# A change to a kernel

A Trainium2 kernel in raw Bass. Each change is traced through the code before it is run; then its result is given, and at the end why.

## The inputs

From the reference program:

~~~python
D_MODEL = 1024
BATCH = 1
SEQ = 1024
DEPTH = 2
GRID_W = 64
CTX_LEN = 256
HEAD_DIM = 64
BRANCH_W = D_MODEL // 2
MIX_W = 2 * BRANCH_W
NA_HEADS = BRANCH_W // HEAD_DIM
NA_WIN_ROWS = 8
NA_WIN_COLS = 16
GQA_HEADS = BRANCH_W // HEAD_DIM
GQA_KV_HEADS = 2
GQA_GROUP = GQA_HEADS // GQA_KV_HEADS
GQA_KV_W = GQA_KV_HEADS * HEAD_DIM
ROPE_THETA = 10000.0
ROPE_FREQS = HEAD_DIM // 4
Q_BLOCK = 128
RWKV_HEADS = BRANCH_W // HEAD_DIM
DECAY_LORA = 32
ICLR_LORA = 32
HY_WIDTH = BRANCH_W
HY_ORDER = 2
HY_POS_BANDS = 16
HY_POS_DIM = 1 + 2 * HY_POS_BANDS
HY_FILTER_HIDDEN = 64
HY_DECAY_TARGET = 1e-2
HY_FAST_DECAY_PCT = 0.3
HY_SLOW_DECAY_PCT = 1.5
NORM_EPS = 1e-6
RWKV_GN_EPS = 64e-5
N_ATTN_LAYERS = (DEPTH + 1) // 2
N_REC_LAYERS = DEPTH // 2
ATTN_SPLITS = (BRANCH_W, BRANCH_W, BRANCH_W, BRANCH_W, BRANCH_W, GQA_KV_W, GQA_KV_W, BRANCH_W)
ATTN_IN = 6 * BRANCH_W + 2 * GQA_KV_W
RWKV_SHIFT_W = 3 * BRANCH_W + 2 * DECAY_LORA + 2 * ICLR_LORA
DEPTH_2 = 1
CHUNK = 128
def setup_inputs(seed=0):
    out = dict(first_inputs(seed))
    for name, value in second_inputs(seed + 1).items():
        if name != "x":
            out[name + "_2"] = value
    return out
def setup_inputs(seed=0):
    import zlib
    import numpy as np
    out = dict(_drawn_inputs(seed))
    spreads = {}
    factors = {'gqa_q_gain': 6.051,
     'gqa_k_gain': 5.809,
     'rwkv_w_up': 3.58,
     'rwkv_gn_w': 4.69,
     'rwkv_gn_b': 3.771}
    for name, (base, spread) in spreads.items():
        noise = np.random.default_rng([zlib.crc32(name.encode()), seed]).standard_normal(out[name].shape)
        drawn = base * np.exp(spread * noise) if base else spread * noise
        out[name] = jnp.asarray(drawn.astype(out[name].dtype))
    for name, factor in factors.items():
        out[name] = (out[name] * factor).astype(out[name].dtype)
    return out
~~~

## The kernel

This version passes the check below. Parts that the changes do not touch are left out, as marked.

~~~python
from contextlib import ExitStack
import numpy as np
import concourse.bass as bass
from concourse import mybir
F32 = mybir.dt.float32
F32R = mybir.dt.float32r
ACT = mybir.ActivationFunctionType
ALU = mybir.AluOpType
AX = mybir.AxisListType
P = 128
D = 1024
KT = D // P
LAT = 1024
CTX = 256
TOK = LAT + CTX
# ... lines 16 to 18 left out
HEADS = 8
# ... lines 20 to 27 left out
        self.eng, self.sem, self.n = eng, sem, 0
# ... lines 29 to 36 left out
class Stage:
# ... lines 38 to 41 left out
    def sb(self, name, shape, dt=F32, side="left"):
        return self.stack.enter_context(self.nc.sbuf_tensor(f"{self.name}_{name}", shape, dt, side=side))
    def ps(self, name, shape=(P, 512), dt=F32):
        return self.stack.enter_context(self.nc.psum_tensor(f"{self.name}_{name}", list(shape), dt))
# ... lines 46 to 87 left out
        def blocks(v):
            return v.rearrange("p (b t) -> p b t", t=P)
# ... lines 90 to 254 left out
        to = bass.ds(i * 2 * P + p * P, P)
# ... lines 256 to 263 left out
def norm_stage(nc, name, ident, tiles, xT, x_of, y_of=None, gate=None, y_row=None, z_row=None, z_out=None,
               modA=None, modB=None):
# ... lines 266 to 276 left out
        loaded = [st.sem(f"loaded{p}") for p in range(2)]
        row_in = st.sem("row_in")
        z_ready, ss_ready, ms_ready, rt_ready, xn_ready, trans, evac, stored, dve_seq, zz = (st.sem(n) for n in (
            "z_ready", "ss_ready", "ms_ready", "rt_ready", "xn_ready", "trans", "evac", "stored", "dve_seq", "zz"))
# ... lines 281 to 388 left out
        stored = [st.sem(f"stored{r}") for r in range(R)]
# ... lines 390 to 479 left out
        loaded = [st.sem(f"loaded{p}") for p in range(2)]
        gains_in, ss_ready, ms_ready, rt_ready, roped, trans, evac_a, evac_v, stored, dve_seq = (st.sem(n) for n in (
            "gains_in", "ss_ready", "ms_ready", "rt_ready", "roped", "trans", "evac_a", "evac_v", "stored", "dve_seq"))
# ... lines 483 to 565 left out
def attention_stage(nc, name, ident, loops, K, nk, units, loads, NLOAD, kv_shared, o_out, window=None, causal=None):
# ... lines 567 to 570 left out
    with Stage(nc, name) as st:
# ... lines 572 to 594 left out
        loaded = [st.sem(f"loaded{s}") for s in range(2)]
        scored, maxed, probs, trans, turned, summed, normed, stored, dve_seq, bias_ready = (st.sem(n) for n in (
            "scored", "maxed", "probs", "trans", "turned", "summed", "normed", "stored", "dve_seq", "bias_ready"))
# ... lines 598 to 624 left out
        with loop:
            with nc.Block() as block:
# ... lines 627 to 694 left out
                    def turn(w):
                        if w >= 2:
                            act.wait_ge(summed, w - 1)
                        for g, tl in enumerate(groups[w]):
                            n = first[w] + g
                            act.wait_ge(trans, n + 1)
                            nc.scalar.copy(probT[w % 2][:, tl[0]:tl[-1] + 1, :],
                                           pt[n % 3][:, 0:len(tl) * P].rearrange("p (b t) -> p b t", t=P)).then_inc(turned, 1)
# ... lines 703 to 708 left out
                def _(dve):
                    link = Linked(dve, dve_seq)
                    def maximum(w):
# ... lines 712 to 716 left out
                        if window is not None and u["bias"] is not None:
# ... lines 718 to 720 left out
                            src = biased[w % 2]
# ... lines 722 to 812 left out
C = 64
NCH = TOK // C
CCH = CTX // C
# ... lines 816 to 818 left out
        zeroed, stored = st.sem("zeroed"), st.sem("stored")
# ... lines 820 to 829 left out
def rwkv_feature_stage(nc, ap, ident, U2, FE, segments):
    place = [(row0 + i * P, out0 + i * P) for tiles, row0, out0 in segments for i in range(tiles)]
    NT = len(place)
    with Stage(nc, "feat") as st:
# ... lines 834 to 851 left out
        loaded = [st.sem(f"loaded{b}") for b in range(2)]
# ... lines 853 to 856 left out
        with nc.Block() as block:
            @block.sync
            def _(sp):
                def load(n):
                    if n >= 2:
                        sp.wait_ge(shifted, n - 1)
                        sp.wait_ge(summed, n - 1)
                    row = place[n][0]
                    for a in range(3):
                        sp.dma_start(u[n % 2][a][:, :], U2[row + a - 1:row + a - 1 + P, 0:RW]).then_inc(loaded[n % 2], 16)
# ... lines 867 to 907 left out
            def _(act):
                def begin(n):
# ... lines 910 to 914 left out
                    nc.scalar.copy(lora[:, 1, :, 0:32], s[b][:, 1600:1664].rearrange("p (j r) -> p j r", r=32)).then_inc(tanh, 1)
# ... lines 916 to 922 left out
                    nc.scalar.copy(loraT[:, :, :], pz[b][:, 0:2 * P].rearrange("p (a t) -> p a t", a=2)).then_inc(turned, 1)
# ... lines 924 to 946 left out
            def _(pe):
                pe.wait_ge(const_in, 16 * 11)
                pe.wait_ge(zeroed, 3)
                for n in range(NT):
# ... lines 951 to 957 left out
                    pe.wait_ge(turned, n + 1)
# ... lines 959 to 962 left out
            def _(dve):
# ... lines 964 to 980 left out
                def finish(n):
# ... lines 982 to 987 left out
                    dve.tensor_tensor(field(n, 2), field(n, 2), ss[:, b, :].rearrange("p (a b) -> p a b", b=2).unsqueeze(3).to_broadcast([P, 4, 2, HD]), ALU.mult).then_inc(kk_ready, 1)
                    dve.wait_ge(gates, n + 1)
                    for d in range(2):
                        link(dve.scalar_tensor_tensor(out=tmp[:, d, :], in0=z[b][:, 2 + d, :], scalar=-1.0, in1=ka_row[:, :], op0=ALU.add, op1=ALU.mult))
                    for d in range(2):
                        for q in range(2):
                            ins = dve.scalar_tensor_tensor(out=f[b][:, q, 16 + 12 * d:20 + 12 * d, :], in0=split(tmp[:, d, :])[:, :, q, :], scalar=1.0,
                                                           in1=split(s[b][:, 512:1024])[:, :, q, :], op0=ALU.add, op1=ALU.mult)
                    ins.then_inc(done_v, 1)
                begin(0)
                for n in range(NT):
                    if n + 1 < NT:
                        begin(n + 1)
                    finish(n)
def rwkv_scan_stage(nc, ap, ident, FE, Y):
    NP2 = HEADS // 2
    LEV = 6
    with Stage(nc, "scan") as st:
# ... lines 1006 to 1014 stand in the diff
        qa = [st.sb(f"qa{d}", [P, 2, NP2, P]) for d in range(2)]
        qk = [[st.sb(f"qk{d}{c}", [P, 2, NP2, P]) for c in range(2)] for d in range(2)]
        AR = [[st.sb(f"AR{d}{c}", [P, 2, NP2, P]) for c in range(2)] for d in range(2)]
        As = [st.sb(f"As{d}", [P, NP2, 2, C]) for d in range(2)]
        KB = [st.sb(f"KB{d}", [P, 2, NP2, P]) for d in range(2)]
        GA = [st.sb(f"GA{d}", [P, NP2, C]) for d in range(2)]
        GR = [[st.sb(f"GR{d}{c}", [P, NP2, P]) for c in range(2)] for d in range(2)]
        GK = [[st.sb(f"GK{d}{c}", [P, NP2, 2, P]) for c in range(2)] for d in range(2)]
        X = [st.sb(f"X{d}", [P, LEV, NP2, P]) for d in range(2)]
        T = [st.sb(f"T{d}", [P, NP2, C]) for d in range(2)]
        TT = [[st.sb(f"TT{d}{c}", [P, NP2, P]) for c in range(2)] for d in range(2)]
        Pm = [st.sb(f"Pm{d}", [P, NP2, C]) for d in range(2)]
        Wm = [st.sb(f"Wm{d}", [P, NP2, C]) for d in range(2)]
        Un = [st.sb(f"Un{d}", [P, NP2, C]) for d in range(2)]
        Yo = [[st.sb(f"Yo{d}{c}", [P, NP2, C]) for c in range(2)] for d in range(2)]
# ... lines 1030 to 1037 stand in the diff
        def at(d, n):
            if d == 0:
                return n
            return CCH - 1 - n if n < CCH else NCH - 1 + CCH - n
        def emits(n):
            return n >= CCH
        def flat(v):
            return v.rearrange("p a t -> p (a t)")
        def keep(d, x):
# ... lines 1047 to 1053 stand in the diff
            def _(sp):
                sp.dma_start(tri[:, :, :], ap["tri"]).then_inc(const_in, 16)
# ... lines 1056 to 1072 stand in the diff
                            for b in range(2):
                                sp.dma_start(Yv[d][at(d, n) - CCH, b], Yo[d][n % 2][HALF[b], :, :]).then_inc(e[d][f"stored{n % 2}_"], 16)
                for d in range(2):
                    for c in range(2):
# ... lines 1077 to 1109 stand in the diff
                            s, b = e[d], bank[d]
                            pe.wait_ge(s["a_out"], 6 * n + 6)
                            pe.wait_ge(s["kb_out"], 2 * n + 2 - x)
# ... lines 1113 to 1130 stand in the diff
                        for h in range(NP2):
                            mm = pe.matmul(b[1][:, 256 + h * C:256 + (h + 1) * C], TT[d][n % 2][:, h, :], Pm[d][:, h, :], start=True, stop=True)
                        mm.then_inc(s["dt_mm"], 1)
                def mix_w(n):
                    for d in range(2):
                        s, b = e[d], bank[d]
                        pe.wait_ge(s["masked"], 4 * n + 4)
                        if n:
                            pe.wait_ge(s["s_out"], n)
                            if emits(n - 1):
# ... lines 1141 to 1148 stand in the diff
                        s, b = e[d], bank[d]
                        pe.wait_ge(s["w_out"], n + 1)
                        pe.wait_ge(s["dt_out"], 5 * n + 5)
# ... lines 1152 to 1206 stand in the diff
                            s, v = e[d], bank[d][of][:, :].rearrange("p (h t) -> p h t", t=P)
                            act.wait_ge(s["turned"], 4 * n + 2 * x + 1)
                            if n:
                                act.wait_ge(s["grams"], 2 * n)
                            if n >= 2:
                                act.wait_ge(s["ys_mm"], n - 1)
                            for b in range(2):
                                nc.scalar.copy(As[d][HALF[b], :, x, :], v[HALF[b], :, HALF[b]]).then_inc(s["a_out"], 1)
                            nc.scalar.copy(AR[d][n % 2][:, x, :, :], v).then_inc(s["a_out"], 1)
                def gram_a(n):
                    for d in range(2):
                        s = e[d]
                        act.wait_ge(s["grams"], 2 * n + 1)
                        if n:
                            act.wait_ge(s["levels"], 12 * n)
                        nc.scalar.copy(GA[d][:, :, :], bank[d][2][:, :].rearrange("p (h x t) -> p h x t", x=2, t=C)[:, :, 0, :]).then_inc(s["ga"], 1)
                def level(n, l):
                    for d in range(2):
                        s, b = e[d], bank[d]
                        act.wait_ge(s["p_mm"], 5 * n + l)
                        if n or l > 1:
                            act.wait_ge(s["dt_mm"], 5 * n + l - 1)
                        nc.scalar.copy(flat(Pm[d][:, :, :]), b[1][:, 0:256]).then_inc(s["p_out"], 1)
                def w_out(n):
                    for d in range(2):
# ... lines 1232 to 1272 stand in the diff
                            if l == 0:
# ... lines 1274 to 1287 stand in the diff
                for t in zero:
                    dve.memset(t, 0.0).then_inc(cleared, 1)
# ... lines 1290 to 1316 stand in the diff
                        dve.wait_ge(s["turned"], 4 * n + k)
                        if n:
                            dve.wait_ge(s["grams"], 2 * n)
                        dve.tensor_copy(KB[d][:, x, :, :], bank[d][1][:, :].rearrange("p (h t) -> p h t", t=P)).then_inc(s["kb_out"], 1)
                def u_out(n):
                    for d in range(2):
                        s, b = e[d], bank[d]
                        dve.wait_ge(s["u_mm"], n + 1)
# ... lines 1325 to 1346 stand in the diff
                        dve.wait_ge(s["levels"], 12 * n + 2)
                        if n >= 2:
# ... lines 1349 to 1368 stand in the diff
                        dve.wait_ge(s["dt_mm"], 5 * n + l)
                        link[d](dve.tensor_tensor(flat(T[d][:, :, :]), flat(T[d][:, :, :]), b[1][:, 256:512], ALU.subtract))
                        for h in range(2):
                            if l < LEV - 1:
                                ins = dve.transpose(tt[HALF[h], :, HALF[h]], T[d][HALF[h], :, :])
                            else:
                                lo, hi = slice(h * C, h * C + 32), slice(h * C + 32, (h + 1) * C)
                                to, of = (lo, hi) if d == 0 else (hi, lo)
                                ins = dve.transpose(tt[to, :, of], T[d][of, :, 0:32] if d == 0 else T[d][of, :, 32:C])
                            ins.then_inc(s["seq"], 1)
# ... lines 1379 to 1402 stand in the diff
    own = s // C == t // C
    tri = np.stack([own & (s <= t), own & (s < t), own & (s >= t), own & (s > t)], 1).astype(f)
    s, t = np.meshgrid(np.arange(P) % C, np.arange(C), indexing="ij")
    masks = [s < t, s <= t, s > t, s >= t]
    for before in (True, False):
        for n in range(6):
            b = 1 << n
            same = (s // (2 * b)) == (t // (2 * b))
            masks.append(same & (s // b < t // b if before else s // b > t // b))
    return tri, np.ascontiguousarray(np.stack(masks, 1).astype(f))
HY0 = RW + HW
def rows(dram, pairs=False):
    return dram.rearrange("(n q p) d -> n q p d", q=2, p=P) if pairs else dram.rearrange("(n p) d -> n p d", p=P)
def hyena_conv3_stage(nc, ap, U2, HX):
    W3 = 3 * HW
    with Stage(nc, "conv3") as st:
        u = [[st.sb(f"u{p}{a}", [P, W3]) for a in range(3)] for p in range(2)]
        t = [st.sb(f"t{p}", [P, W3]) for p in range(2)]
        taps = st.sb("taps", [P, 3, W3])
        const_in, stored = st.sem("const_in"), st.sem("stored")
        loaded = [st.sem(f"loaded{p}") for p in range(2)]
        done = [st.sem(f"done{p}") for p in range(2)]
        seq = [st.sem(f"seq{p}") for p in range(2)]
# ... lines 1426 to 1432 left out
        with nc.Fori(0, LT // 2) as i:
            with nc.Block() as block:
                @block.sync
                def _(sp):
                    for p in range(2):
                        for a in range(3):
                            src = rows(U2[LAT0 + a - 1:LAT0 + a - 1 + LAT, HY0:HY0 + W3], True)
                            sp.dma_start(u[p][a][:, :], src[i, p]).then_inc(loaded[p], 16)
# ... lines 1441 to 1445 left out
                def conv(eng, p):
                    link = Linked(eng, seq[p])
                    eng.wait_ge(loaded[p], 48)
# ... lines 1449 to 1453 left out
                    eng.tensor_tensor(t[p][:, :], t[p][:, :], u[p][2][:, :], ALU.add).then_inc(done[p], 1)
# ... lines 1455 to 1461 left out
def hyena_stage(nc, ap, HX, O):
    with Stage(nc, "hy") as st:
# ... lines 1464 to 1468 left out
        with Stage(nc, "hyp") as sr:
# ... lines 1470 to 1472 left out
            KS = st.sb("KS", [P, 4, 4, HW])
            Y = st.sb("Y", [P, 4, 4, HW])
            zs = st.sb("zs", [P, 4, HW])
            t0 = st.sb("t0", [P, 2, HW])
# ... lines 1477 to 1481 left out
def hyena_filters(nc, ap, HX, z, plus, minus, rk, Kn, Fm, f_in):
    TWO_PI_HI, TWO_PI_LO = 6.28125, float(2 * np.pi - 6.28125)
    MAGIC = 12582912.0
    with Stage(nc, "hyf") as sf:
# ... lines 1486 to 1491 left out
        turn = sf.sb("turn", [64, LAT])
# ... lines 1493 to 1501 left out
        small_in, set_, hid_mm, reduced, sine, taps_mm, tapped, taps_out, squared, sums, root, seq, z_in, nyq = (sf.sem(n) for n in names)
        win_in = [sf.sem(f"win_in{p}") for p in range(2)]
        with nc.Block() as block:
            @block.sync
            def _(sp):
                for to, of in ((feats[:, :], ap["hy_feats"]), (w1[:, :], ap["hy_w1"][0]), (w2[:, :], ap["hy_w2"][0]), (w3[0:64, :], ap["hy_w3"][0]),
                               (b12[:, 0:1], ap["hy_b1"][0].rearrange("(p o) -> p o", o=1)), (b12[:, 1:2], ap["hy_b2"][0].rearrange("(p o) -> p o", o=1)),
                               (alt[:, :], ap["alternate"]), (w3[64:65, :], ap["hy_b3"][0].unsqueeze(0))):
                    sp.dma_start(to, of, allow_slow_non_contiguous=True).then_inc(small_in, 16)
# ... lines 1511 to 1520 left out
            def _(pe):
                pe.wait_ge(small_in, 128)
                pe.wait_ge(set_, 2)
                for lay, (w, src) in enumerate(((w1, feats), (w2, hid))):
                    for h in range(2):
                        if lay:
                            pe.wait_ge(sine, h + 1)
                        pe.matmul(ph[h][0:64, :], w[:, :], src[0:33 if lay == 0 else 64, h * 512:(h + 1) * 512], start=True, stop=True).then_inc(hid_mm, 1)
# ... lines 1529 to 1600 left out
def hyena_product(dve, link, Z, K, Y, work, special):
    zs, t0, t1, od = work
# ... lines 1603 to 1631 left out
def hyena_spectra(nc, ap, z, KS, Y, Fm, f_in, plus, minus, Kn, work):
    zs, od = work[0], work[3]
    with Stage(nc, "hys") as ss:
        k0 = ss.sb("k0", [P, 4, HW])
        bank = [ss.ps(f"bank{i}") for i in range(8)]
        mm_done, copied, taken, seq = (ss.sem(n) for n in ("mm_done", "copied", "taken", "seq"))
        signals = [("z", 0), ("z", 1), (0, 0), (0, 1), (1, 0), (1, 1)]
        with nc.Block() as block:
# ... lines 1640 to 1671 left out
            def _(dve):
                link = Linked(dve, seq)
                for j in range(4):
                    for i, (what, r) in enumerate(signals):
                        n = 6 * j + i
                        dve.wait_ge(copied, n + 1)
                        to = zs[:, :, :] if what == "z" else (k0[:, :, :] if what == 0 else KS[:, j, :, :])
# ... lines 1679 to 1692 left out
        bank = [st.ps(f"bank{i}") for i in range(8)]
        skip_in, x_in, summed, z_out, y_out, z_mm, copied, taken, y_ready, stored, seq = (st.sem(n) for n in (
            "skip_in", "x_in", "summed", "z_out", "y_out", "z_mm", "copied", "taken", "y_ready", "stored", "seq"))
# ... lines 1696 to 1815 left out
        const_in, ms_ready, rt_ready, centred, squared, done, stored = (st.sem(n) for n in (
            "const_in", "ms_ready", "rt_ready", "centred", "squared", "done", "stored"))
        loaded = [st.sem(f"loaded{p}") for p in range(2)]
        bonus_in = [st.sem(f"bonus_in{p}") for p in range(2)]
        seq, pseq = st.sem("seq"), st.sem("pseq")
# ... lines 1821 to 1889 left out
        tri = st.sb("tri", [P, P])
        ones = st.sb("ones", [P, P])
        pc = st.ps("pc")
        loaded, x_ready, exped, lns, lf, mm_done, seq = (st.sem(n) for n in ("loaded", "x_ready", "exped", "lns", "lf", "mm_done", "seq"))
# ... lines 1894 to 1934 left out
        loaded = [st.sem(f"loaded{p}") for p in range(2)]
        filled = [st.sem(f"filled{p}") for p in range(2)]
        trans, evac, stored = (st.sem(n) for n in ("trans", "evac", "stored"))
# ... lines 1938 to 2006 left out
        tri = st.sb("tri", [P, P])
# ... lines 2008 to 2011 left out
        const_in, trans, gelu, centred, squared, ms_ready, rt_ready, v_ready, mixed, done, stored, seq = (st.sem(n) for n in (
            "const_in", "trans", "gelu", "centred", "squared", "ms_ready", "rt_ready", "v_ready", "mixed", "done", "stored", "seq"))
        loaded = [st.sem(f"loaded{p}") for p in range(2)]
# ... lines 2015 to 2088 left out
def project_stage(nc, name, ident, nt, xT, o_of, w_dram, x_of, mod_of, gates_of=None, o_gain=None, gate_of=None,
                  y_row=None, z_row=None, z_out=None):
# ... lines 2091 to 2165 left out
                def turn(m):
                    pe.wait_ge(gated, m + 1)
                    if m:
                        pe.wait_ge(o_low, m)
                    for b in range(2):
                        for k in range(4):
                            mm = pe.transpose(pt[b][:, k * P:(k + 1) * P], o[m % 2][:, (4 * b + k) * P:(4 * b + k + 1) * P], ident[:, :])
                        mm.then_inc(turned, 1)
# ... lines 2174 to 2478 left out
        h_high, h_low, w_high, w_low, step_done, summed, emptied_a, emptied_v, stored = (st.sem(n) for n in (
            "h_high", "h_low", "w_high", "w_low", "step_done", "summed", "emptied_a", "emptied_v", "stored"))
# ... lines 2481 to 2587 left out
        ident = st.sb("ident", [P, P])
# ... lines 2589 to 2649 left out
    tri, scan_masks = scan_constants()
    feats, window, dft, idft, alt = hyena_constants()
    s, t = np.meshgrid(np.arange(P), np.arange(P), indexing="ij")
    return dict(ident=np.eye(P, dtype=np.float32), rope=rope_table(), window_mask=window_mask(), tri=tri, scan_masks=scan_masks,
                hy_feats=feats, hy_window=window, dft=dft, idft=idft, alternate=alt,
                tri128=(s <= t).astype(np.float32),
                causal_mask=np.where(s >= t, 0.0, -1e30).astype(np.float32))
# ... lines 2657 to 2677 left out
~~~

## The check

Each version is built for the chip and then run in the instruction-level simulator with its race detector on. The run must end, and the outputs must be finite and agree with the reference within bounds. A version can fail by a data race, a semaphore race, a deadlock, NaN or inf, wrong values, a read of memory that it has not written, or a refusal by the build. The simulator fills memory that was never written with NaN and refuses most reads of bytes that still belong to an earlier tile.

## Change 1, to the kernel above

~~~diff
--- before.py
+++ after.py
@@ -1006,9 +1006,9 @@
         tri = st.sb("tri", [P, 4, P])
         masks = st.sb("masks", [P, 16, C])
         one = st.sb("one", [P, 1])
-        S = [st.sb(f"S{d}", [P, NP2, C]) for d in range(2)]
+        S = [[st.sb(f"S{d}{c}", [P, NP2, C]) for c in range(2)] for d in range(2)]
         Sd = [st.sb(f"Sd{d}", [P, NP2, C]) for d in range(2)]
-        F = [[st.sb(f"F{d}{c}", [P, 6, NP2, C]) for c in range(2)] for d in range(2)]
+        F = [[st.sb(f"F{d}{c}", [P, 6, NP2, C]) for c in range(3)] for d in range(2)]
         ex = [st.sb(f"ex{d}", [P, 3, NP2, C]) for d in range(2)]
         eT = [[st.sb(f"eT{d}{c}", [P, NP2]) for c in range(2)] for d in range(2)]
         LW = [st.sb(f"LW{d}", [P, NP2, P]) for d in range(2)]
@@ -1030,8 +1030,8 @@
         bank = [[st.ps(f"bank{d}{b}") for b in range(4)] for d in range(2)]
         const_in, cleared = st.sem("const_in"), st.sem("cleared")
         e = [{n: st.sem(f"{n}{d}") for n in (
-            "loaded0_", "loaded1_", "blocks", "sums", "exps", "scaled", "turned", "a_out", "kb_out", "grams", "ga", "masked", "levels", "t0",
-            "p_mm", "p_out", "dt_mm", "dt_out", "w_mm", "w_out", "u_mm", "u_out", "ys_mm", "y_out", "sd_out", "s_out", "stored0_", "stored1_", "seq")} for d in range(2)]
+            "loaded0_", "loaded1_", "loaded2_", "blocks", "sums", "exps", "scaled", "turned", "a_out", "kb_out", "grams", "ga", "masked", "levels", "t0",
+            "p_mm", "p_out", "dt_mm", "dt_out", "w_mm", "w_out", "u_mm", "u_out", "s_mm", "ys_mm", "y_out", "sd_out", "s_out", "stored0_", "stored1_", "seq")} for d in range(2)]
         FEv = FE.rearrange("(n c) b f -> n c b f", c=C)
         Yv = [Y[d].rearrange("(n c) (a b w) -> n b c a w", c=C, b=2, w=HD) for d in range(2)]
         HALF = [slice(0, C), slice(C, P)]
@@ -1047,7 +1047,7 @@
             return masks[:, 2 * d + x, :]
         def lev(d, l):
             return masks[:, 4 + 6 * d + l, :]
-        zero = [t[:, :, :] for d in range(2) for t in (S[d], LW[d], GR[d][0], GR[d][1])]
+        zero = [t[:, :, :] for d in range(2) for t in (S[d][0], LW[d], GR[d][0], GR[d][1], TT[d][0], TT[d][1])]
         zero += [t[:, :, :, :] for d in range(2) for t in (qa[d], X[d], qk[d][0], qk[d][1], GK[d][0], GK[d][1])]
         with nc.Block() as block:
             @block.sync
@@ -1056,17 +1056,18 @@
                 sp.dma_start(masks[:, :, :], ap["scan_masks"]).then_inc(const_in, 16)
                 def load(n):
                     for d in range(2):
-                        if n >= 2:
-                            sp.wait_ge(e[d]["ys_mm"], n - 1)
-                            sp.wait_ge(e[d]["scaled"], 8 * (n - 1))
+                        if n >= 3:
+                            sp.wait_ge(e[d]["ys_mm"], n - 2)
+                            sp.wait_ge(e[d]["scaled"], 8 * (n - 2))
                         for b in range(2):
-                            sp.dma_start(F[d][n % 2][HALF[b], 0:3, :, :], FEv[at(d, n)][:, b, 0:3 * 256]).then_inc(e[d][f"loaded{n % 2}_"], 16)
-                            sp.dma_start(F[d][n % 2][HALF[b], 3:6, :, :], FEv[at(d, n)][:, b, (3 + 3 * d) * 256:(6 + 3 * d) * 256]).then_inc(e[d][f"loaded{n % 2}_"], 16)
+                            sp.dma_start(F[d][n % 3][HALF[b], 0:3, :, :], FEv[at(d, n)][:, b, 0:3 * 256]).then_inc(e[d][f"loaded{n % 3}_"], 16)
+                            sp.dma_start(F[d][n % 3][HALF[b], 3:6, :, :], FEv[at(d, n)][:, b, (3 + 3 * d) * 256:(6 + 3 * d) * 256]).then_inc(e[d][f"loaded{n % 3}_"], 16)
                 load(0)
                 load(1)
+                load(2)
                 for n in range(NCH):
-                    if n + 2 < NCH:
-                        load(n + 2)
+                    if n + 3 < NCH:
+                        load(n + 3)
                     if emits(n):
                         for d in range(2):
                             sp.wait_ge(e[d]["y_out"], n - CCH + 1)
@@ -1077,33 +1078,33 @@
                         sp.wait_ge(e[d][f"stored{c}_"], 16 * (NCH - CCH))
             @block.tensor
             def _(pe):
-                def sums(n):
+                def sums(n, d):
+                    s, b, f = e[d], bank[d], F[d][n % 3]
+                    pe.wait_ge(s[f"loaded{n % 3}_"], 64 * (n // 3 + 1))
+                    if n:
+                        pe.wait_ge(s["masked"], 4 * n)
+                    lw = flat(f[:, 3, :, :])
+                    pe.matmul(b[0][:, 0:256], tri[:, 2 * d, :], lw, start=True, stop=True)
+                    pe.matmul(b[0][:, 256:512], tri[:, 2 * d + 1, :], lw, start=True, stop=True)
+                    pe.wait_ge(s["blocks"], 2 * n + 2)
+                    for h in range(NP2):
+                        mm = pe.matmul(b[2][:, h:h + 1], LW[d][:, h, :], one[:, :], start=True, stop=True)
+                    mm.then_inc(s["sums"], 1)
+                def turn(n, x):
+                    to = (2, 1, 0, 1)[x]
                     for d in range(2):
-                        s, b, f = e[d], bank[d], F[d][n % 2]
-                        pe.wait_ge(s[f"loaded{n % 2}_"], 64 * (n // 2 + 1))
-                        if n:
-                            pe.wait_ge(s["masked"], 4 * n)
+                        s, b = e[d], bank[d]
+                        pe.wait_ge(s["scaled"], 8 * n + 2 * x + 2)
+                        if x == 0:
+                            pe.wait_ge(s["exps"], 4 * n + 4)
+                        if x == 1 and n:
                             pe.wait_ge(s["dt_out"], 5 * n)
-                        lw = flat(f[:, 3, :, :])
-                        pe.matmul(b[0][:, 0:256], tri[:, 2 * d, :], lw, start=True, stop=True)
-                        pe.matmul(b[0][:, 256:512], tri[:, 2 * d + 1, :], lw, start=True, stop=True)
-                        pe.wait_ge(s["blocks"], 2 * n + 2)
+                        if x == 3:
+                            pe.wait_ge(s["kb_out"], 2 * n + 1)
+                        src = qa[d][:, x // 2, :, :] if x % 2 == 0 else qk[d][n % 2][:, 1 - x // 2, :, :]
                         for h in range(NP2):
-                            mm = pe.matmul(b[1][:, h:h + 1], LW[d][:, h, :], one[:, :], start=True, stop=True)
-                        mm.then_inc(s["sums"], 1)
-                def turn(n):
-                    for x, to in ((0, 2), (1, 1), (2, 0), (3, 1)):
-                        for d in range(2):
-                            s, b = e[d], bank[d]
-                            pe.wait_ge(s["scaled"], 8 * n + 2 * x + 2)
-                            if x == 1:
-                                pe.wait_ge(s["exps"], 4 * n + 4)
-                            if x == 3:
-                                pe.wait_ge(s["kb_out"], 2 * n + 1)
-                            src = qa[d][:, x // 2, :, :] if x % 2 == 0 else qk[d][n % 2][:, 1 - x // 2, :, :]
-                            for h in range(NP2):
-                                mm = pe.transpose(b[to][:, h * P:(h + 1) * P], src[:, h, :], ident[:, :])
-                            mm.then_inc(s["turned"], 1)
+                            mm = pe.transpose(b[to][:, h * P:(h + 1) * P], src[:, h, :], ident[:, :])
+                        mm.then_inc(s["turned"], 1)
                 def grams(n):
                     for x, to in ((1, 2), (0, 0)):
                         for d in range(2):
@@ -1113,18 +1114,19 @@
                             for h in range(NP2):
                                 mm = pe.matmul(b[to][:, h * P:(h + 1) * P], KB[d][:, x, h, :], As[d][:, h, :, :].rearrange("p x t -> p (x t)"), start=True, stop=True)
                             mm.then_inc(s["grams"], 1)
-                def level(n, l):
+                def level_p(n, l):
                     for d in range(2):
                         s, b = e[d], bank[d]
                         pe.wait_ge(s["levels"], 12 * n + 2 * l + 2)
                         if l == 1:
-                            pe.wait_ge(s["t0"], 3 * n + 3)
+                            pe.wait_ge(s["t0"], 4 * n + 4)
                             pe.wait_ge(s["kb_out"], 2 * n + 2)
                         else:
                             pe.wait_ge(s["dt_out"], 5 * n + l - 1)
                         for h in range(NP2):
                             mm = pe.matmul(b[1][:, h * C:(h + 1) * C], X[d][:, l, h, :], T[d][:, h, :], start=True, stop=True)
                         mm.then_inc(s["p_mm"], 1)
+                def level_dt(n, l):
                     for d in range(2):
                         s, b = e[d], bank[d]
                         pe.wait_ge(s["p_out"], 5 * n + l)
@@ -1141,8 +1143,8 @@
                                 pe.wait_ge(s["y_out"], n - CCH)
                         for h in range(NP2):
                             hc = slice(h * C, (h + 1) * C)
-                            pe.matmul(b[3][:, hc], AR[d][n % 2][:, 0, h, :], S[d][:, h, :], start=True, stop=False)
-                            mm = pe.matmul(b[3][:, hc], GK[d][n % 2][:, h, 0, :], F[d][n % 2][:, 1, h, :], start=False, stop=True)
+                            pe.matmul(b[3][:, hc], AR[d][n % 2][:, 0, h, :], S[d][n % 2][:, h, :], start=True, stop=False)
+                            mm = pe.matmul(b[3][:, hc], GK[d][n % 2][:, h, 0, :], F[d][n % 3][:, 1, h, :], start=False, stop=True)
                         mm.then_inc(s["w_mm"], 1)
                 def mix_u(n):
                     for d in range(2):
@@ -1152,55 +1154,66 @@
                         for h in range(NP2):
                             mm = pe.matmul(b[3][:, 256 + h * C:256 + (h + 1) * C], TT[d][n % 2][:, h, :], Wm[d][:, h, :], start=True, stop=True)
                         mm.then_inc(s["u_mm"], 1)
-                def mix_ys(n):
+                def mix_s(n):
                     for d in range(2):
-                        s, b, f = e[d], bank[d], F[d][n % 2]
+                        s, b, f = e[d], bank[d], F[d][n % 3]
                         pe.wait_ge(s["u_out"], n + 1)
                         for h in range(NP2):
                             hc = slice(256 + h * C, 256 + (h + 1) * C)
                             pe.matmul(b[3][:, hc], qk[d][n % 2][:, 0, h, :], f[:, 1, h, :], start=True, stop=False)
                             mm = pe.matmul(b[3][:, hc], qk[d][n % 2][:, 1, h, :], Un[d][:, h, :], start=False, stop=True)
+                        mm.then_inc(s["s_mm"], 1)
                         if not emits(n):
-                            mm.then_inc(s["ys_mm"], 1)
-                            continue
-                        for h in range(NP2):
-                            hc = slice(h * C, (h + 1) * C)
-                            pe.matmul(b[3][:, hc], AR[d][n % 2][:, 1, h, :], S[d][:, h, :], start=True, stop=False)
-                            pe.matmul(b[3][:, hc], GK[d][n % 2][:, h, 1, :], f[:, 1, h, :], start=False, stop=False)
-                            mm = pe.matmul(b[3][:, hc], GR[d][n % 2][:, h, :], Un[d][:, h, :], start=False, stop=True)
+                            pe.sem_inc(s["ys_mm"], 1)
+                def mix_y(n, d, h):
+                    s, b, hc = e[d], bank[d], slice(h * C, (h + 1) * C)
+                    if h == 0:
+                        pe.wait_ge(s["s_out"], n + 1)
+                    pe.matmul(b[3][:, hc], AR[d][n % 2][:, 1, h, :], S[d][n % 2][:, h, :], start=True, stop=False)
+                    pe.matmul(b[3][:, hc], GK[d][n % 2][:, h, 1, :], F[d][n % 3][:, 1, h, :], start=False, stop=False)
+                    mm = pe.matmul(b[3][:, hc], GR[d][n % 2][:, h, :], Un[d][:, h, :], start=False, stop=True)
+                    if h == NP2 - 1:
                         mm.then_inc(s["ys_mm"], 1)
+                pieces = {(1, 1): ((0, 0), (0, 1)), (2, 0): ((0, 2),), (3, 0): ((0, 3),), (4, 0): ((1, 0),), (4, 1): ((1, 1), (1, 2)), (5, 0): ((1, 3),)}
                 pe.wait_ge(const_in, 32)
                 pe.wait_ge(cleared, len(zero) + 1)
+                for d in range(2):
+                    sums(0, d)
                 for n in range(NCH + 1):
-                    if n < NCH:
-                        sums(n)
                     if n:
                         mix_w(n - 1)
                     if n < NCH:
-                        turn(n)
+                        for x in range(3):
+                            turn(n, x)
                     if n:
                         mix_u(n - 1)
                     if n < NCH:
+                        turn(n, 3)
                         grams(n)
                     if n:
-                        mix_ys(n - 1)
-                    if n < NCH:
-                        for l in range(1, LEV):
-                            level(n, l)
+                        mix_s(n - 1)
+                    for l in range(1, LEV):
+                        for half in range(2):
+                            if n < NCH:
+                                (level_dt if half else level_p)(n, l)
+                            if n and emits(n - 1):
+                                for d, h in pieces.get((l, half), ()):
+                                    mix_y(n - 1, d, h)
+                            if n + 1 < NCH and half and l in (2, 3):
+                                sums(n + 1, l - 2)
             @block.scalar
             def _(act):
-                def exps(n):
-                    for d in range(2):
-                        s, b = e[d], bank[d]
-                        act.wait_ge(s["sums"], n + 1)
-                        if n:
-                            act.wait_ge(s["scaled"], 8 * n)
-                        if n >= 2:
-                            act.wait_ge(s["s_out"], n - 1)
-                        nc.scalar.activation(flat(ex[d][:, 0, :, :]), b[0][:, 256:512], ACT.Exp).then_inc(s["exps"], 1)
-                        nc.scalar.activation(flat(ex[d][:, 2, :, :]), b[0][:, 0:256], ACT.Exp, scale=-1.0).then_inc(s["exps"], 1)
-                        nc.scalar.activation(flat(ex[d][:, 1, :, :]), b[0][:, 0:256], ACT.Exp).then_inc(s["exps"], 1)
-                        nc.scalar.activation(eT[d][n % 2][:, :], b[1][:, 0:NP2], ACT.Exp).then_inc(s["exps"], 1)
+                def exps(n, d):
+                    s, b = e[d], bank[d]
+                    act.wait_ge(s["sums"], n + 1)
+                    if n:
+                        act.wait_ge(s["scaled"], 8 * n)
+                    if n >= 2:
+                        act.wait_ge(s["s_out"], n - 1)
+                    nc.scalar.activation(flat(ex[d][:, 0, :, :]), b[0][:, 256:512], ACT.Exp).then_inc(s["exps"], 1)
+                    nc.scalar.activation(flat(ex[d][:, 2, :, :]), b[0][:, 0:256], ACT.Exp, scale=-1.0).then_inc(s["exps"], 1)
+                    nc.scalar.activation(flat(ex[d][:, 1, :, :]), b[0][:, 0:256], ACT.Exp).then_inc(s["exps"], 1)
+                    nc.scalar.activation(eT[d][n % 2][:, :], b[2][:, 0:NP2], ACT.Exp).then_inc(s["exps"], 1)
                 def turned(n):
                     for x, of in ((0, 2), (1, 0)):
                         for d in range(2):
@@ -1232,41 +1245,43 @@
                         s, b = e[d], bank[d]
                         act.wait_ge(s["w_mm"], n + 1)
                         nc.scalar.copy(flat(Wm[d][:, :, :]), b[3][:, 0:256]).then_inc(s["w_out"], 1)
-                def y_out(n):
-                    for d in range(2):
-                        s, b = e[d], bank[d]
-                        act.wait_ge(s["ys_mm"], n + 1)
-                        act.wait_ge(s["s_out"], n + 1)
-                        if n >= CCH + 2:
-                            act.wait_ge(s[f"stored{n % 2}_"], 32 * ((n - CCH) // 2))
-                        nc.scalar.copy(flat(Yo[d][n % 2][:, :, :]), b[3][:, 0:256]).then_inc(s["y_out"], 1)
+                def y_out(n, d):
+                    s, b = e[d], bank[d]
+                    act.wait_ge(s["ys_mm"], n + 1)
+                    if n >= CCH + 2:
+                        act.wait_ge(s[f"stored{n % 2}_"], 32 * ((n - CCH) // 2))
+                    nc.scalar.copy(flat(Yo[d][n % 2][:, :, :]), b[3][:, 0:256]).then_inc(s["y_out"], 1)
+                for d in range(2):
+                    exps(0, d)
                 for n in range(NCH + 1):
-                    if n < NCH:
-                        exps(n)
                     if n:
                         w_out(n - 1)
                     if n < NCH:
                         turned(n)
                         gram_a(n)
-                    if n and emits(n - 1):
-                        y_out(n - 1)
-                    if n < NCH:
-                        for l in range(1, LEV):
+                    for l in range(1, LEV):
+                        if n < NCH:
                             level(n, l)
+                        if n + 1 < NCH and l in (2, 3):
+                            exps(n + 1, l - 2)
+                        if n and emits(n - 1) and l >= 4:
+                            y_out(n - 1, l - 4)
             @block.gpsimd
             def _(pool):
                 def blocks(n):
                     for d in range(2):
                         s = e[d]
-                        pool.wait_ge(s[f"loaded{n % 2}_"], 64 * (n // 2 + 1))
+                        pool.wait_ge(s[f"loaded{n % 3}_"], 64 * (n // 3 + 1))
                         if n:
                             pool.wait_ge(s["sums"], n)
                         for b in range(2):
-                            pool.tensor_copy(LW[d][HALF[b], :, HALF[b]], F[d][n % 2][HALF[b], 3, :, :]).then_inc(s["blocks"], 1)
+                            pool.tensor_copy(LW[d][HALF[b], :, HALF[b]], F[d][n % 3][HALF[b], 3, :, :]).then_inc(s["blocks"], 1)
                 pool.wait_ge(const_in, 32)
                 pool.wait_ge(cleared, len(zero) + 1)
                 blocks(0)
                 for n in range(NCH):
+                    if n + 1 < NCH:
+                        blocks(n + 1)
                     for l in range(LEV):
                         for d in range(2):
                             s = e[d]
@@ -1274,14 +1289,12 @@
                                 pool.wait_ge(s["ga"], n + 1)
                             if n:
                                 if l == 0:
-                                    pool.wait_ge(s["t0"], 3 * n)
+                                    pool.wait_ge(s["t0"], 4 * n)
                                 else:
                                     pool.wait_ge(s["p_mm"], 5 * (n - 1) + l)
                             for b in range(2):
                                 pool.tensor_tensor(X[d][HALF[b], l, :, HALF[b]], GA[d][HALF[b], :, :],
                                                    lev(d, l)[HALF[b], :].unsqueeze(1).to_broadcast([C, NP2, C]), ALU.mult).then_inc(s["levels"], 1)
-                    if n + 1 < NCH:
-                        blocks(n + 1)
             @block.vector
             def _(dve):
                 link = [Linked(dve, e[d]["seq"]) for d in range(2)]
@@ -1290,27 +1303,27 @@
                 dve.memset(one[:, :], 1.0).then_inc(cleared, 1)
                 dve.wait_ge(cleared, len(zero) + 1)
                 dve.wait_ge(const_in, 32)
-                def scaled(n):
-                    for x, (fld, ee) in enumerate(((2, 0), (5, 2), (0, 1), (4, 2))):
-                        for d in range(2):
-                            s = e[d]
-                            if x == 0:
-                                dve.wait_ge(s[f"loaded{n % 2}_"], 64 * (n // 2 + 1))
-                                if n:
-                                    dve.wait_ge(s["turned"], 4 * n)
-                                if n >= 2:
-                                    dve.wait_ge(s["ys_mm"], n - 1)
-                            dve.wait_ge(s["exps"], 4 * n + {0: 1, 2: 2, 1: 3}[ee])
-                            to = qa[d][:, x // 2, :, :] if x % 2 == 0 else qk[d][n % 2][:, 1 - x // 2, :, :]
-                            for b in range(2):
-                                dve.tensor_tensor(to[HALF[b], :, HALF[b]], F[d][n % 2][HALF[b], fld, :, :], ex[d][HALF[b], ee, :, :], ALU.mult).then_inc(s["scaled"], 1)
+                def scaled(n, x):
+                    fld, ee = ((2, 0), (5, 2), (0, 1), (4, 2))[x]
+                    for d in range(2):
+                        s = e[d]
+                        if x == 0:
+                            dve.wait_ge(s[f"loaded{n % 3}_"], 64 * (n // 3 + 1))
+                            if n:
+                                dve.wait_ge(s["turned"], 4 * n)
+                            if n >= 2:
+                                dve.wait_ge(s["s_mm"], n - 1)
+                        dve.wait_ge(s["exps"], 4 * n + {0: 1, 2: 2, 1: 3}[ee])
+                        to = qa[d][:, x // 2, :, :] if x % 2 == 0 else qk[d][n % 2][:, 1 - x // 2, :, :]
+                        for b in range(2):
+                            dve.tensor_tensor(to[HALF[b], :, HALF[b]], F[d][n % 3][HALF[b], fld, :, :], ex[d][HALF[b], ee, :, :], ALU.mult).then_inc(s["scaled"], 1)
                 def decay(n):
                     for d in range(2):
                         s = e[d]
                         dve.wait_ge(s["exps"], 4 * n + 4)
                         if n:
                             dve.wait_ge(s["s_out"], n)
-                        dve.tensor_tensor(Sd[d][:, :, :], S[d][:, :, :], eT[d][n % 2][:, :].unsqueeze(2).to_broadcast([P, NP2, C]), ALU.mult).then_inc(s["sd_out"], 1)
+                        dve.tensor_tensor(Sd[d][:, :, :], S[d][n % 2][:, :, :], eT[d][n % 2][:, :].unsqueeze(2).to_broadcast([P, NP2, C]), ALU.mult).then_inc(s["sd_out"], 1)
                 def kb_out(n, x, k):
                     for d in range(2):
                         s = e[d]
@@ -1325,22 +1338,22 @@
                         if n:
                             dve.wait_ge(s["ys_mm"], n)
                         dve.tensor_scalar(flat(Un[d][:, :, :]), b[3][:, 256:512], -1.0, None, ALU.mult).then_inc(s["u_out"], 1)
-                def masked(n):
-                    for g, of in ((1, 2), (0, 0)):
-                        for d in range(2):
-                            s, v = e[d], bank[d][of][:, :].rearrange("p (h x t) -> p h x t", x=2, t=C)
+                def masked(n, g):
+                    of = 2 * g
+                    for d in range(2):
+                        s, v = e[d], bank[d][of][:, :].rearrange("p (h x t) -> p h x t", x=2, t=C)
+                        if g:
+                            dve.wait_ge(s["ga"], n + 1)
+                        dve.wait_ge(s["grams"], 2 * n + 2 - g)
+                        if n >= 2:
+                            dve.wait_ge(s["ys_mm"], n - 1)
+                        for b in range(2):
+                            hb = HALF[b]
                             if g:
-                                dve.wait_ge(s["ga"], n + 1)
-                            dve.wait_ge(s["grams"], 2 * n + 2 - g)
-                            if n >= 2:
-                                dve.wait_ge(s["ys_mm"], n - 1)
-                            for b in range(2):
-                                hb = HALF[b]
-                                if g:
-                                    dve.tensor_tensor(GR[d][n % 2][hb, :, hb], v[hb, :, 1, :], keep(d, 1)[hb, :].unsqueeze(1).to_broadcast([C, NP2, C]), ALU.mult).then_inc(s["masked"], 1)
-                                else:
-                                    dve.tensor_tensor(GK[d][n % 2][hb, :, :, hb], v[hb, :, :, :], masks[hb, 2 * d:2 * d + 2, :].unsqueeze(1).to_broadcast([C, NP2, 2, C]),
-                                                      ALU.mult).then_inc(s["masked"], 1)
+                                dve.tensor_tensor(GR[d][n % 2][hb, :, hb], v[hb, :, 1, :], keep(d, 1)[hb, :].unsqueeze(1).to_broadcast([C, NP2, C]), ALU.mult).then_inc(s["masked"], 1)
+                            else:
+                                dve.tensor_tensor(GK[d][n % 2][hb, :, :, hb], v[hb, :, :, :], masks[hb, 2 * d:2 * d + 2, :].unsqueeze(1).to_broadcast([C, NP2, 2, C]),
+                                                  ALU.mult).then_inc(s["masked"], 1)
                 def start(n):
                     for d in range(2):
                         s, tt = e[d], TT[d][n % 2]
@@ -1349,20 +1362,22 @@
                             dve.wait_ge(s["u_mm"], n - 1)
                         if n:
                             dve.wait_ge(s["p_mm"], 5 * n)
-                        dve.tensor_tensor(tt[:, :, :], ident[:, :].unsqueeze(1).to_broadcast([P, NP2, P]), X[d][:, 0, :, :], ALU.subtract).then_inc(s["t0"], 1)
-                    for d in range(2):
-                        s, tt = e[d], TT[d][n % 2]
-                        dve.wait_ge(s["t0"], 3 * n + 1)
+                        for b in range(2):
+                            dve.tensor_tensor(tt[HALF[b], :, HALF[b]], ident[HALF[b], HALF[b]].unsqueeze(1).to_broadcast([C, NP2, C]),
+                                              X[d][HALF[b], 0, :, HALF[b]], ALU.subtract).then_inc(s["t0"], 1)
+                        dve.wait_ge(s["t0"], 4 * n + 2)
                         for b in range(2):
                             dve.transpose(T[d][HALF[b], :, :], tt[HALF[b], :, HALF[b]]).then_inc(s["t0"], 1)
                 def state(n):
                     for d in range(2):
-                        s, b = e[d], bank[d]
-                        dve.wait_ge(s["ys_mm"], n + 1)
+                        s, b, to = e[d], bank[d], S[d][(n + 1) % 2]
+                        dve.wait_ge(s["s_mm"], n + 1)
                         dve.wait_ge(s["sd_out"], n + 1)
-                        link[d](dve.tensor_tensor(S[d][:, :, :], b[3][:, 256:512].rearrange("p (h i) -> p h i", i=C),
+                        if n:
+                            dve.wait_ge(s["ys_mm"], n)
+                        link[d](dve.tensor_tensor(to[:, :, :], b[3][:, 256:512].rearrange("p (h i) -> p h i", i=C),
                                                   eT[d][n % 2][:, :].unsqueeze(2).to_broadcast([P, NP2, C]), ALU.mult))
-                        dve.tensor_tensor(S[d][:, :, :], S[d][:, :, :], Sd[d][:, :, :], ALU.add).then_inc(s["s_out"], 1)
+                        dve.tensor_tensor(to[:, :, :], to[:, :, :], Sd[d][:, :, :], ALU.add).then_inc(s["s_out"], 1)
                 def level(n, l):
                     for d in range(2):
                         s, b, tt = e[d], bank[d], TT[d][n % 2]
@@ -1379,24 +1394,29 @@
                             link[d].n += 1
                         dve.wait_ge(s["seq"], link[d].n)
                         dve.sem_inc(s["dt_out"], 1)
+                for x in range(4):
+                    scaled(0, x)
                 for n in range(NCH + 1):
                     if n < NCH:
-                        scaled(n)
                         kb_out(n, 1, 2)
                     if n:
                         decay(n - 1)
+                        u_out(n - 1)
                     if n < NCH:
                         kb_out(n, 0, 4)
-                    if n:
-                        u_out(n - 1)
-                    if n < NCH:
-                        masked(n)
+                        start(n)
                     if n:
                         state(n - 1)
                     if n < NCH:
-                        start(n)
+                        masked(n, 1)
                         for l in range(1, LEV):
                             level(n, l)
+                            if l == 1:
+                                masked(n, 0)
+                            if n + 1 < NCH and l >= 3:
+                                scaled(n + 1, l - 3)
+                        if n + 1 < NCH:
+                            scaled(n + 1, 3)
 def scan_constants():
     s, t = np.meshgrid(np.arange(P), np.arange(P), indexing="ij")
     f = np.float32
~~~

### Trace

1. Hunks in order.
- Allocation: `S` becomes two buffers per direction and `F` three. Semaphores `loaded2_` and `s_mm` are new. `zero` takes `S[d][0]`, `TT[d][0]` and `TT[d][1]`.
- Sync: loads run three ahead, gated by `ys_mm >= n-2` and `scaled >= 8*(n-2)`.
- PE: `sums(n, d)` moves into the previous trip's levels, and its column sums go to bank 2. `turn` is split by x and `level` into p and dt halves. `mix_ys` becomes `mix_s` plus piecewise `mix_y`. Trips that do not emit raise `ys_mm` by `pe.sem_inc`.
- ACT: `exps(n+1, d)` follows levels 2 and 3; `y_out` follows levels 4 and 5.
- Pool: `blocks(n+1)` precedes the levels.
- DVE: `scaled` and `masked` are split, `start` comes earlier and writes only diagonal blocks, and `state` writes the other `S`.

2. Space. In bytes: tri 2048, masks 4096, S 4096, Sd 2048, F 36864, ex 6144, LW 4096, qa 8192, qk 16384, AR 16384, As 4096, KB 8192, GA 2048, GR 8192, GK 16384, X 24576, T 2048, TT 8192, Pm/Wm/Un 6144, Yo 4096. That is 184320 plus small tiles, against about 208 KiB usable. Growth is 14 KiB. Allocations of the enclosing stages are left out, but about 28 KB remain.

3. Is unwritten memory read? `S[d][0]` is cleared. `S[d][1]` is written whole by `state(0)` before `mix_w(1)`, which waits `s_out >= 1`. `start` writes only `tt[HALF[b], :, HALF[b]]`; the off-diagonal halves that `mix_u` reads are zeroed, as both TT are in `zero` and PE waits `cleared >= len(zero) + 1`. The inputs `ident[HALF[b], HALF[b]]` and `X[d][HALF[b], 0, ...]` start on the same partition.

4. `t0` now counts two subtractions and two transposes, four per trip. Transposes wait `4*n + 2`, PE level 1 waits `4*n + 4`, and Pool waits `4*n` before rewriting level 0. The counts agree.

5. `S` reuse. `state(5)` writes `S[0]`, last read by `mix_y(4)`; it waits `ys_mm >= 5`, which covers n=0..4. `state(1)` writes `S[0]`, read by `mix_w(0)` and by `decay(0)`. `mix_w(0)` precedes `mix_s(0)`, and `state(0)` waited `s_mm >= 1`; `decay(0)` is covered by `sd_out`. Ordered.

6. Banks 0 and 2. `sums(n+1, d)` waits `masked >= 4*(n+1)`: two increments from `masked(n, 1)` reading bank 2, and two from `masked(n, 0)` reading bank 0. The former waits `ga`, so ACT's bank 2 read is finished too. `exps` reads both banks after `sums`; `turn(n, 0)` overwrites bank 2 only after `exps >= 4*n + 4`, and `turn(n, 2)` reaches bank 0 later in the same PE stream. No open collision.

7. Banks 1 and 3. `turn(n, 1)` waits `dt_out >= 5*n`; level 1 waits both `kb_out`. In bank 3, `mix_s` waits `u_out`, `state` reads after `s_mm`, and `mix_y` at h=0 waits `s_out >= n + 1`. `y_out` reads after `ys_mm`, and the next `mix_w` waits both `s_out` and `y_out`. The pieces give h=0..3 for each d, with d=0 ending at (3,0) and d=1 at (5,0). Each start/stop group is closed before another opens in that bank.

8. Deadlock, middle trip n=6? `scaled(7,0)` on DVE after level 3 needs `exps(7,1)`, which needs `sums(7,1)` after PE's `level_dt(6,3)`. That needs `masked >= 28`, given after DVE level 1, and `blocks(7)`, which waits only `sums >= 7`, issued in PE trip 5. `load(7)` waits `ys_mm >= 5`, reached in PE trip 5. `y_out(5,1)` waits for the piece at (5,0), before `level_dt(6,5)` needs ACT's level 5. No cycle. On trip NCH the loop still issues the last `mix_y` and `y_out`.

9. Early `scaled(n+1, x)`. qa is free after `turned >= 4*(n+1)`. `qk[(n+1)%2]` was last read by `mix_s(n-1)`, covered by `s_mm >= n`. `ex` is guarded by `scaled >= 8*(n+1)` before `exps(n+1)`. `eT` is guarded by `s_out >= n`. These close.

10. What does `pe.sem_inc(s["ys_mm"], 1)` order? For n=0..3 (CCH=4) the old `mm.then_inc(s["ys_mm"], 1)` was attached to the last matmul. Now the matmul raises `s_mm`, and `ys_mm` rises by a separate PE instruction with no wait on `s_mm` in front. The Trainium skill's PSUM page says that an increment on a trailing sequencer instruction such as a nop fires once earlier engine work is dispatched, not completed; an engine-attached update signals completion. The printed DVE code does it differently: `dve.wait_ge(s["seq"], link[d].n)` precedes `dve.sem_inc(s["dt_out"], 1)`.

11. Does some waiter rely on that alone? `u_out(1)` rewrites Un after `ys_mm >= 1`, but `state(0)` came earlier on DVE with `s_mm >= 1`, so it is covered. `state(1)` is covered by `s_mm >= 2`. AR[0] and GK[0] at n=2 were read by `mix_w(0)`, whose completion ACT saw by `w_mm`, and DVE by the later `u_mm` and `s_mm`. Those close.

12. `load(3)` on sync does not close so. It overwrites `F[d][0][HALF[b], 0:3, :, :]`, field 1 included, after `ys_mm >= 1` and `scaled >= 8`. `mix_s(0)` reads that field in `pe.matmul(b[3][:, hc], qk[d][n % 2][:, 0, h, :], f[:, 1, h, :], ...)`. `scaled >= 8` comes from DVE products finished before trip 0's turns, so it says nothing about `mix_s(0)`. Sync waits on no `s_mm`, `s_out` or `u_out` before `load(3)`. Thus the DMA write and the PE read have only the detached increment between them. `load(4)` to `load(6)` stand the same way with n=1..3. From n=4 `ys_mm` is attached to the matmul of `mix_y`, and `load(7)` onwards is ordered.

13. Weighing. The likely consequence is an ordering report rather than wrong values. The remaining doubt is whether the simulator treats a PE `sem_inc` as following completed matmuls; the Trainium skill describes the opposite for sequencer instructions. No deadlock, uninitialised read or space fault was found. The forecast is a data race on `F[d][0]`, between `mix_s(0)` and `load(3)`.

Verdict before the run: it fails with a data race (chance of passing: 30 in 100).

### Result

The version failed with a data race.

~~~text
RaceCondition: Single-core race (core 0)
WRITE(scan_F00) without proper synchronization with prior op READ(scan_F00) which is PE instruction #8408, but this WRITE is only synchronized with PE instructions through #8391. The current op is SDMA packets on HWDGE queue of SP (qSPDynamicHW) engines 0,1,2,3,4,5,6,7,8,9,10,11,12,13,14,15 (#483 on engine 0).
Prior Instruction I-9118 :  PE Matmult wait:S[scan_u_out0]>=1 out=[dt.float32@scan_bank03_set+256:[[512, 128], [1, 64]]] in=[dt.float32@scan_F00_set+256:[[1536, 128], [1, 64]], dt.float32@scan_qk00_set:[[1024, 128], [1, 128]]] start_tensor_calc=True stop_tensor_calc=False tile_size=(128, 128) tile_position=(0, 0) 
Current Instruction I-8497 :  SP DMACopy wait:S[scan_scaled0]>=8 out=[dt.float32@scan_F00_set:[[1536, 64], [1, 768]]] in=[dt.float32@s_FE_set+884736:[[4608, 64], [1, 768]]] queue=qSPDynamicHW mode=Copy oob_is_err=True cce_op=AluOpType.bypass single_packet=False ant_dge_precooked=False  update:S[scan_loaded0_0]+=16
~~~

## Trying a fix

Steps 10 to 12 found this. PE #8408 (I-9118) is the field-1 read of `scan_F00` in `mix_s(0)`; I-8497 is the first DMA of `load(3)`, synchronized only through PE #8391. Waiting for `s_mm` before the detached `ys_mm` increment restores its meaning for every waiter.

~~~diff
--- before.py
+++ after.py
@@ -1165,4 +1165,5 @@
                         mm.then_inc(s["s_mm"], 1)
                         if not emits(n):
+                            pe.wait_ge(s["s_mm"], n + 1)
                             pe.sem_inc(s["ys_mm"], 1)
                 def mix_y(n, d, h):
~~~

For n=0..3 the last `mix_s` matmul raises `s_mm` to n+1 on completion, so `ys_mm` now rises after its reads and `load(3)` to `load(6)` are ordered. This is the wait-then-increment form of `dt_out`. No count or space changes. The wait needs only matmuls already issued, whose `u_out` does not depend on the new increment, so no cycle arises. A second race hidden by this one is the main risk. Chance of passing: 86 in 100.

The patched version passed the check.

The pass confirms that the detached increment was the fault, and it bore out the forecast: no second race showed (the patched version was not run on a chip). The patch cures it by making `ys_mm` follow completion. In chunks 0 to 3 the PE stream now waits in each direction until `mix_s` completes. By the printed waits, a further `s_mm` wait in `load` would also order the DMA without that wait on PE; it was not run.

## Why change 1 failed

The deciding rule is the Trainium skill's PSUM page: semaphore ops are sequencer instructions and may fire once earlier engine work is dispatched, while an increment attached to the matmul fires on its completion.

Before the change, non-emitting chunks used `mm.then_inc(s["ys_mm"], 1)`, so the wait in `load` meant that the reads of `F` had finished. With the detached increment, a chip could overwrite field 1 before the matmul reads it; this was not run there.

The trace in hindsight. Steps 10 and 12 decided it and named the exact pair. Step 8 is false in saying that `blocks(7)` "waits only `sums >= 7`": it also waits `loaded1_ >= 192`. Step 12 is false in "finished before trip 0's turns": `turn(0, x)` waits `scaled` 2, 4, 6 and 8, so only `turn(0, 3)` needs all eight; the race stands regardless. The first result settles step 13's doubt: the checker does not take a PE `sem_inc` as completion of earlier matmuls. The patched version shows that it does accept one placed behind a wait on a matmul-attached semaphore.

To carry over. When a change moves a completion increment off an engine instruction onto a separate `sem_inc` on the same engine, check each waiter that takes that count as completion. The work it relies on must be covered by a wait or an explicit drain: for instance an increment attached to an engine instruction, waited on before the `sem_inc` or by the waiter itself, directly or through other waits, or a drain before the `sem_inc`; putting the increment on a drain also serves.
